# A change to a kernel

A Trainium2 kernel in Tile. Each change is traced through the code before it is run; then its result is given, and at the end why.

## The inputs

From the reference program:

~~~python
D_MODEL = 1024
BATCH = 1
SEQ = 512
DEPTH = 1
D_MIX = D_MODEL
D_ATTN = D_MIX // 2
D_LRU = D_MIX - D_ATTN
HEAD_DIM = 64
N_ATTN_HEADS = D_ATTN // HEAD_DIM
N_LRU_BLOCKS = 8
LRU_BLOCK = D_LRU // N_LRU_BLOCKS
CONV_WIDTH = 4
LRU_C = 8.0
Q_BLOCK = 128
N_GROUPS = 4
EXPERTS_PER_GROUP = 4
N_EXPERTS = N_GROUPS * EXPERTS_PER_GROUP
TOP_K_IN_GROUP = 2
D_EXPERT = D_MODEL // 2
LN_EPS = 1e-5
RMS_EPS = 1e-6
NEG_INF = -1e30
DEEPNORM_ALPHA = (2.0 * DEPTH) ** 0.25
DEEPNORM_BETA = (8.0 * DEPTH) ** -0.25
D_IN = 3 * D_ATTN + N_ATTN_HEADS + 2 * D_LRU
_first_inputs = first_inputs
_narrow_inputs = first_inputs
GRID_W = 64
CTX_LEN = 256
NA_HEADS = 8
NA_WIN_R = 8
NA_WIN_C = 16
GQA_HEADS = 8
GQA_KV_HEADS = 2
ROPE_THETA = 10000.0
N_EXPERTS_2 = 32
TOP_K = 4
D_FF = D_MODEL
SWIGLU_LIMIT = 7.0
SWIGLU_ALPHA = 1.702
EXPERT_BLOCK = 128
NORM_EPS = 1e-6
NA_WIDTH = NA_HEADS * HEAD_DIM
GQA_WIDTH = GQA_HEADS * HEAD_DIM
GQA_KV_WIDTH = GQA_KV_HEADS * HEAD_DIM
def setup_inputs(seed=0):
    out = dict(first_inputs(seed))
    for name, value in second_inputs(seed + 1).items():
        if name != "x":
            out[name + "_2"] = value
    return out
def setup_inputs(seed=0):
    import zlib
    import numpy as np
    out = dict(_drawn_inputs(seed))
    spreads = {}
    factors = {'ctx_2': 6.953,
     'c_ctx_2': 2.818,
     'b_mod_2': 8.0,
     'g_pre_mix_2': 8.0,
     'g_post_mix_2': 8.0,
     'g_pre_ffn_2': 8.0,
     'g_post_ffn_2': 28.038,
     'rpb_2': 51.382,
     'g_qnorm_2': 8.0,
     'g_knorm_2': 8.0,
     'b_router_2': 47.466,
     'b_gu_2': 43.319,
     'b_dn_2': 64.0}
    for name, (base, spread) in spreads.items():
        noise = np.random.default_rng([zlib.crc32(name.encode()), seed]).standard_normal(out[name].shape)
        drawn = base * np.exp(spread * noise) if base else spread * noise
        out[name] = __import__('jax').numpy.asarray(drawn.astype(out[name].dtype))
    for name, factor in factors.items():
        out[name] = (out[name] * factor).astype(out[name].dtype)
    return out
~~~

## The kernel

This version passes the check below. Parts that the changes do not touch are left out, as marked.

~~~python
from contextlib import ExitStack
import itertools
import numpy as np
import concourse.bass as bass
import concourse.tile as tile
from concourse import mybir
from concourse.bass import ds
from concourse.masks import make_identity
F32 = mybir.dt.float32
F32R = mybir.dt.float32r
BF = mybir.dt.bfloat16
I32 = mybir.dt.int32
U32 = mybir.dt.uint32
AF = mybir.ActivationFunctionType
OP = mybir.AluOpType
AX = mybir.AxisListType.X
# ... lines 17 to 25 stand in the diff
SPL = {2: (-11, -10.5, -10, -9.5, -9), 1: (-0.5, -0.5, -0.5, -0.5, -0.5)}
PLAN = {2: (0, 1, 2, 3, 4, 5), 1: (-4, -3, -1, 0, 1, 2)}
# ... lines 28 to 34 stand in the diff
    def run(self):
        tc = self.tc
        with ExitStack() as es:
            self.cp = es.enter_context(tc.tile_pool(name="const", bufs=1))
            self.tiny = es.enter_context(tc.tile_pool(name="tiny", bufs=4))
            self.dp = es.enter_context(tc.tile_pool(name="dram", bufs=1, space=bass.MemoryType.DRAM))
            self.pt = es.enter_context(tc.tile_pool(name="pt", bufs=2, space=bass.MemoryType.PSUM))
            self.px = es.enter_context(tc.tile_pool(name="px", bufs=2, space=bass.MemoryType.PSUM))
            self.lsm = es.enter_context(tc.tile_pool(name="lists", bufs=1))
            self.consts()
            with ExitStack() as early, ExitStack() as late:
                for f in (self.mixer1, self.moe1, self.mixer2, self.moe2):
                    if f == self.moe2:
                        early.close()
                    with ExitStack() as ps:
                        self.ps = ps
                        if f in (self.moe1, self.moe2):
                            self.pm = self.pool("pm", 4, space=bass.MemoryType.PSUM)
                        f()
                    if f == self.mixer1:
                        self.ps = late
                        self.lg = self.pool("late", 1)
                        self.ps = early
                        self.eg = self.pool("early", 1)
    def pool(self, name, bufs, **kw):
        return self.ps.enter_context(self.tc.tile_pool(name=name, bufs=bufs, reuse_waits="tile", **kw))
    def tagged(self, tags):
        pools = {g: self.pool("t" + g, 1) for g in tags}
        r = type("R", (), {})()
        r.tile = lambda shape, dt, name, tag: pools[tag].tile(shape, dt, name=name, tag=tag)
        return r
    def mm(self, out, lhsT, rhs, start, stop):
        self.nc.tensor.matmul(out, lhsT, rhs, start=start, stop=stop)
    def mm3(self, out, ah, al, bh, bl, start, stop):
        self.mm(out, ah, bh, start, False)
        self.mm(out, ah, bl, False, False)
        self.mm(out, al, bh, False, stop)
    def rings(self, n, raw, split, first=True):
        self.wn = n
        if first and raw:
            self.rw = self.pool("raw", raw)
        self.hp = self.pool("hp", split)
        self.lp = self.pool("lp", split)
        if not first:
            self.rw = self.pool("raw", raw)
    def raw(self, src, eng=None):
        t = self.rw.tile([128, self.wn], F32, name="wraw")
        if len(src.shape) == 3:
            v = t[:, :src.shape[1] * src.shape[2]].rearrange("p (k e) -> p k e", k=src.shape[1])
        else:
            v = t[:, :src.shape[1]]
        (eng or self.nc.sync).dma_start(v, src)
        return v
    def raw_halves(self, src):
        ts = [self.raw(src[:, 1024 * a:1024 * a + 1024]) for a in range(2)]
        return [t[:, 512 * a:512 * a + 512] for t in ts for a in range(2)]
    def split(self, v):
        nc = self.nc
        k, e = v.shape[1], v.shape[2]
        h = self.hp.tile([128, 1024], F32R, name="whi")[:, :k * e].rearrange("p (k e) -> p k e", k=k)
        l = self.lp.tile([128, 1024], F32R, name="wlo")[:, :k * e].rearrange("p (k e) -> p k e", k=k)
        nc.scalar.activation(h, v, AF.Copy)
        nc.vector.tensor_sub(l, v, h.bitcast(F32))
# ... lines 98 to 115 left out
    def rsqrt(self, v, n, eps, scale=1.0):
# ... lines 117 to 119 left out
        ve.tensor_scalar(y0.bitcast(I32), a.bitcast(I32), -0.5, 1597463007.0, op0=OP.mult, op1=OP.add)
# ... lines 121 to 135 left out
    def consts(self):
# ... lines 137 to 145 left out
        jp = cp.tile([128, 128], I32, name="jp")
# ... lines 147 to 151 left out
        self.slots = cp.tile([128, 128], F32, name="slots")
        nc.gpsimd.iota(self.slots, pattern=[[1, 128]], base=0, channel_multiplier=0,
# ... lines 154 to 183 left out
    def load_silu(self, srcs):
        nc, cp = self.nc, self.cp
        s32 = cp.tile([128, 8, 32], F32, name=f"s32_{len(srcs)}")
        for i, s in enumerate(srcs):
# ... lines 188 to 191 left out
            if len(srcs) == 1:
                nc.vector.tensor_copy(s32, sc[:, :, None].to_broadcast([128, 8, 32]))
            else:
                nc.vector.tensor_copy(s32[:, :, 16 * i:16 * i + 16], sc[:, :, None].to_broadcast([128, 8, 16]))
        return s32
    def mod_steps(self, w, b, s32, i, addv, dst, dctx=None, held=True):
        nc = self.nc
        wv = w.rearrange("(p k) e -> p k e", k=8)
        row = self.modp.tile([128, 512], F32, name="modb", tag="mb", bufs=1)
# ... lines 201 to 216 left out
    def mod2_steps(self, i, held=True):
# ... lines 218 to 242 left out
    def mixer1(self):
# ... lines 244 to 248 left out
        sm = self.pool("m1_small", 1)
        pm = self.pmod = self.pool("pm", 4, space=bass.MemoryType.PSUM)
        self.pmod_tag = "pm"
        def mz(src):
            v_ = wk.tile([128, 512], F32, name="mz", tag="P", bufs=7)
# ... lines 254 to 381 left out
        xg = r8.tile([128, 4, 1030], F32, name="xg", tag="B")
# ... lines 383 to 387 left out
        def gelu(b):
            gb = gbT[:, b, :]
            tt = wk.tile([128, 512], F32, name="P", bufs=7)
# ... lines 391 to 447 left out
        sel8 = [wk.tile([128, 4, 128], F32R, name="sel8", tag="PT", bufs=4)[0:8] for _ in range(2)]
        for a in range(2):
            nc.vector.tensor_copy(sel8[a], self.ident[0:8, 4 * a:4 * a + 4, None].to_broadcast([8, 4, 128]))
# ... lines 451 to 465 left out
        def att_scores(T):
# ... lines 467 to 475 left out
            for a in range(2):
# ... lines 477 to 481 left out
                p = wk.tile([128, 512], F32, name="P", bufs=7)
# ... lines 483 to 486 left out
        def att_turn(T):
            i, n = T.i, 128 * (T.i + 1)
            T.pt = []
            for a in range(2):
# ... lines 491 to 493 left out
                v_ = wk.tile([128, 4, 128], F32, name="PT", bufs=4)
                nc.scalar.activation(v_[:, 0:i + 1, :], pt[:, :n].rearrange("p (j q) -> p j q", q=128), AF.Copy)
                T.pt.append(v_)
        def att_out(T):
            i, hc = T.i, T.hc
            if hc == 0:
                o.append([wk.tile([128, 4, 128], F32R, name="oh"), wk.tile([128, 4, 128], F32R, name="ol")])
            oh, ol = o[i]
# ... lines 502 to 506 left out
            T.sq = self.tiny.tile([128, 128], F32, name="sq", bufs=2)
            nc.scalar.activation(T.sq, po[:, 0:128], AF.Square)
            nc.scalar.activation(oh[:, hc, :], po[:, 0:128], AF.Copy, scale=gat[:, hc:hc + 1])
            nc.vector.scalar_tensor_tensor(ol[:, hc, :], po[:, 0:128], gat[:, hc:hc + 1], oh[:, hc, :].bitcast(F32),
# ... lines 511 to 530 left out
        def wout(s, hf):
            es = slice(hf * 512, hf * 512 + 512)
            H, Lo = [], []
            for k0 in (0, 2):
                v_ = self.raw(w_out[s][:, k0:k0 + 2, es])
                m_ = (nc.vector if s else nc.gpsimd).tensor_mul(v_, v_, gtm[:, None, es].to_broadcast([128, 2, 512]))
# ... lines 537 to 545 left out
        z = wk.tile([128, 512], F32, name="zero", tag="P", bufs=7)
        nc.gpsimd.memset(z, 0.0)
        with self.tc.issue_after(self.last_mul.ins):
            for Y in (self.Y1, self.Y2):
                for c in range(5):
                    nc.gpsimd.dma_start(Y[c * 128:(c + 1) * 128, :].rearrange("p (a n) -> p a n", a=2),
                                        z[:, None, :].to_broadcast([128, 2, 512]))
# ... lines 553 to 570 left out
        def tail_mm(c, hf):
# ... lines 572 to 574 left out
            oh, ol = o[c]
            for b in range(4):
                self.mm3(ps, oh[:, b, :], ol[:, b, :], wa[hf][0][b], wa[hf][1][b], b == 0, b == 3)
# ... lines 578 to 644 left out
    def router(self, loads, sm, g, s):
# ... lines 646 to 660 left out
        nc.gpsimd.tensor_mul(sw, R.wr, s[:, :, None].to_broadcast([128, 8, 32]))
        nc.gpsimd.tensor_mul(R.wr, R.wr, g[:, :, None].to_broadcast([128, 8, 32]))
        nc.vector.reduce_sum(two[:, 0, :], sw.rearrange("p k e -> p e k"), axis=AX)
        nc.vector.reduce_sum(two[:, 1, :], R.wr.rearrange("p k e -> p e k"), axis=AX)
        on = sm.tile([128, 128], F32, name="onesf", tag="gg")
# ... lines 666 to 673 left out
    def logits(self, R, c, xT, r, m=None):
# ... lines 675 to 679 left out
        l4 = self.tiny.tile([128, 128], F32, name="l4", bufs=2)
# ... lines 681 to 684 left out
        if m is not None:
            d = self.tiny.tile([128, 32], F32, name="lgm", bufs=2)
# ... lines 687 to 698 left out
    def weights_of(self, E, K, xf, w, sm, tmp):
# ... lines 700 to 702 left out
        oh = tmp.rearrange("p (c k e) -> p c k e", c=4, k=K)
        nc.vector.tensor_tensor(oh, self.slots[:, None, None, 0:E].to_broadcast([128, 4, K, E]),
                                xf[:, :, 0:K, None].to_broadcast([128, 4, K, E]), op=OP.is_equal)
        nc.vector.reduce_sum(mask, oh.rearrange("p c k e -> p c e k"), axis=AX)
        nc.vector.tensor_tensor(oh, oh, w[:, :, :, None].to_broadcast([128, 4, K, E]), op=OP.mult)
        nc.vector.reduce_sum(comb, oh.rearrange("p c k e -> p c e k"), axis=AX)
        return mask, comb
    def lists(self, E, mask, comb):
        nc, sm = self.nc, self.lsm
        L = self.L = type("L", (), {})()
# ... lines 713 to 719 left out
        pc = self.px.tile([128, 512], F32, name="px")
        for c in range(4):
            self.mm(pc[:, 0:E], self.onesb, maskb[:, c, :], c == 0, c == 3)
        pos = L.pos = sm.tile([128, 4, E], F32, name="pos")
        nc.vector.scalar_tensor_tensor(pos, ps[:, 0:4 * E].rearrange("p (c e) -> p c e", c=4), 1.0, mask,
                                       op0=OP.add, op1=OP.mult)
        nc.vector.tensor_scalar(pos, pos, -1.0, None, op0=OP.add)
        L.comb = comb
        aux = L.aux = sm.tile([128, 4, E, 6], BF, name="aux")
        for c in range(4):
            nc.vector.memset(aux[:, c, :, 0:1], 128.0 * c)
        nc.vector.tensor_copy(aux[:, :, :, 1], self.pcol[:, :, None].to_broadcast([128, 4, E]))
        nc.vector.memset(aux[:, :, :, 2:3], 1.0)
        self.w3(aux[:, :, :, 3], aux[:, :, :, 4], aux[:, :, :, 5], comb, [128, 4, E])
        L.pc, L.E = pc, E
        L.cnt = sm.tile([128, E], F32, name="cnt")
        nc.vector.tensor_copy(L.cnt, pc[:, 0:E])
    def plan(self, fixed, pairs):
        nc, sm, L = self.nc, self.esm, self.L
# ... lines 739 to 742 left out
        oh = sm.tile([E, E], F32, name="plano")
        pm = sm.tile([E, E], F32, name="planm")
        kc = sm.tile([E, 2], F32, name="planc")
        io = self.slots[:, 0:E]
        ve.tensor_scalar(kr, L.cnt, 64.0, None, op0=OP.mult)
        ve.tensor_sub(kr, kr, io)
        ve.tensor_scalar(kr[:, 0:fixed], io[:, 0:fixed], -1.0, 1e6, op0=OP.mult, op1=OP.add)
        ve.tensor_mul(oh, kr[0:E, :], self.ident[0:E, 0:E])
        nc.vector.reduce_sum(kc[:, 0:1], oh, axis=AX)
        yield
        ve.tensor_scalar(oh, kr[0:E, :], kc[:, 0:1], None, op0=OP.is_gt)
        nc.vector.reduce_sum(kc[:, 1:2], oh, axis=AX)
        ve.tensor_scalar(pm, self.rank[E][0:E, :], kc[:, 1:2], None, op0=OP.is_equal)
        yield
        for src, col, k in ((L.pos, self.pcol[0:E, :], 0), (L.comb, kc[:, 1:2], 5)):
            ve.tensor_copy(T[:, 4, :], col.to_broadcast([E, 128]))
            ps = self.pt.tile([128, 512], F32, name="pt")
            for c in range(4):
                nc.tensor.transpose(ps[0:E, c * 128:c * 128 + 128], src[:, c, :], self.ident)
            nc.scalar.activation(T[:, 0:4, :], ps[0:E, :].rearrange("p (c q) -> p c q", c=4), AF.Copy)
            yield
            ps = self.pt.tile([128, 512], F32, name="pt")
            for c in range(5):
                self.mm(ps[:, c * E:c * E + E], T[:, c, :], pm if c < 4 or k == 0 else self.ident[0:E, 0:E], True, True)
            nc.scalar.activation(X[:, k:k + 5, :], ps[:, 0:5 * E].rearrange("p (c e) -> p c e", c=5), AF.Copy)
            if k == 0:
                L.ppos, L.ex, L.rk = X[:, 0:4, :], X[:, 4, :], X[:, 9, :]
                L.exi = sm.tile([1, E], I32, name="exi")
                ve.tensor_copy(L.exi, X[0:1, 4, :])
                yield
        L.paux = sm.tile([128, 4, E, 6], BF, name="paux")
        ve.tensor_copy(L.paux[:, :, :, 0:3], L.aux[:, :, :, 0:3])
        self.w3(L.paux[:, :, :, 3], L.paux[:, :, :, 4], L.paux[:, :, :, 5], X[:, 5:9, :], [128, 4, E], ve)
        L.bpos = sm.tile([128, len(pairs), 4], F32, name="bpos")
        for j, p in enumerate(pairs):
            ve.tensor_scalar(L.bpos[:, j, :], L.ppos[:, :, p], -128.0, None, op0=OP.add)
    def overflow(self, fixed, pairs, fewer):
        nc, sm, L = self.nc, self.esm, self.L
        E, cnt, pos = L.E, L.cnt, L.pos
        nb = sm.tile([128, E], F32, name="nb")
        tmp = sm.tile([128, E], F32, name="nbt")
        pr = sm.tile([128, E], F32, name="nbp")
        nc.vector.tensor_scalar(pr, L.rk, fixed + len(pairs) - 0.5, 64.0, op0=OP.is_lt, op1=OP.mult)
        nc.vector.memset(pr[:, 0:fixed], 0.0)
        nc.vector.tensor_scalar(pr, pr, 128.0, None, op0=OP.add)
        for i in range(len(fewer)):
            nc.vector.tensor_scalar(nb, L.rk, E - sum(fewer[i:]) - 0.5, -32.0, op0=OP.is_gt, op1=OP.mult)
            nc.vector.tensor_add(pr, pr, nb)
        nc.vector.tensor_sub(tmp, cnt, pr)
        nc.vector.tensor_scalar(nb, tmp, 0.0, None, op0=OP.is_gt)
        for lim in (128.0, 256.0, 384.0):
            nc.vector.scalar_tensor_tensor(nb, tmp, lim, nb, op0=OP.is_gt, op1=OP.add)
        one = sm.tile([128, E], F32, name="onesE")
        nc.vector.memset(one, 1.0)
        L.end = sm.tile([128, E], F32, name="ovend")
        nc.vector.tensor_tensor_scan(L.end, one, nb, 0.0, op0=OP.mult, op1=OP.add)
        nc.vector.tensor_sub(tmp, L.end, nb)
        ov = L.ov = sm.tile([128, 4, E], F32, name="ov")
        ge = sm.tile([128, 4, E], F32, name="ovge")
        nc.vector.tensor_tensor(ge, pos, pr[:, None, :].to_broadcast([128, 4, E]), op=OP.is_ge)
        nc.vector.scalar_tensor_tensor(tmp, tmp, 128.0, pr, op0=OP.mult, op1=OP.subtract)
        nc.vector.tensor_tensor(ov, pos, tmp[:, None, :].to_broadcast([128, 4, E]), op=OP.add)
        nc.vector.scalar_tensor_tensor(ov, ov, 1.0, ge, op0=OP.add, op1=OP.mult)
        nc.vector.tensor_scalar(ov, ov, -1.0, None, op0=OP.add)
    def w3(self, h, m, l, w, shape, eng=None):
        ve, sm = eng or self.nc.vector, self.lsm
        r = sm.tile(shape, F32, name="w3r" + str(len(shape)))
        ve.tensor_copy(h, w)
# ... lines 811 to 820 stand in the diff
        for c in range(4):
            self.mm(ps[0:oh.shape[2], 0:6], oh[:, c, :], auxcol(c), c == 0, c == 3)
        return ps
    def list_end(self, ps, n=128):
        nc, sm = self.nc, self.esm
        sb = sm.tile([128, 6], F32, name="slsb", bufs=2)[0:n]
        nc.vector.tensor_copy(sb, ps[0:n, 0:6])
        ig = sm.tile([128, 1], I32, name="ig", bufs=4)[0:n]
        isc = sm.tile([128, 1], I32, name="isc", bufs=6)[0:n]
        f = sm.tile([128, 2], F32, name="slf", bufs=2)[0:n]
        w = sm.tile([128, 1], F32, name="slw", bufs=6)[0:n]
        nc.vector.tensor_add(f[:, 0:1], sb[:, 0:1], sb[:, 1:2])
        nc.vector.tensor_copy(ig, f[:, 0:1])
        nc.vector.tensor_scalar(f[:, 1:2], sb[:, 2:3], self.ntrash[0:n], self.trash[0:n], op0=OP.mult, op1=OP.add)
# ... lines 835 to 842 stand in the diff
        low = self.slot_pools(range(self.nraw - 2))
        if nh == 2:
            self.esm = self.pool("e_small", 1)
        self.rings(2048, 0, self.nsplit)
        if nh == 1:
            self.esm = self.pool("e_small", 1)
        self.ex = self.pool("e_x", 2)
        self.ea = self.pool("e_a", 2)
        high = self.slot_pools(range(self.nraw - 2, self.nraw))
        slots = (low + high)
        it = itertools.cycle([slots[i] for i in order])
        self.rw = type("R", (), {})()
        self.rw.tile = lambda shape, dt, name: next(it).tile(shape, dt, name=name)
    def slot_pools(self, r):
        return [self.pool(f"raw{i}", 1) for i in r]
    def mm_block(self, B, ps, xh, xl, h, l, start, stop):
        if not B.dual:
            self.mm3(ps, xh, xl, h, l, start, stop)
        elif stop:
            self.mm(ps[0:64], xh[:, 0:64], l, False, False)
            self.mm(ps, xh, h, False, True)
        else:
            self.mm(ps, xh, h, start, False)
            self.mm(ps[0:64], xh[:, 0:64], l, False, False)
    def x_gather(self, B):
        B.xg = self.ex.tile([128, 1024], F32, name="xg")
        self.nc.gpsimd.indirect_dma_start(out=B.xg[0:B.n, :], out_offset=None, in_=self.U,
                                          in_offset=bass.IndirectOffsetOnAxis(ap=B.ig[:, :1], axis=0))
    def x_turn(self, B, h2):
        n = B.n
        if h2 == 0:
            B.xh = self.ex.tile([128, 8, 128], F32R, name="xh", bufs=3)
            B.xl = None if B.dual or B.col else self.ex.tile([128, 8, 128], F32R, name="xl", bufs=2)
            if B.col:
                B.xf = B.xh.bitcast(F32)
        B.xt = self.pt.tile([128, 512], F32, name="pt")
        for k in range(4):
            self.nc.tensor.transpose(B.xt[:, k * n:k * n + n], B.xg[0:n, 4 * h2 + k:1024:8], self.ident[0:n, 0:n])
    def x_split(self, B, h2):
        nc = self.nc
        d, n = slice(4 * h2, 4 * h2 + 4), B.n
        pv = B.xt[:, 0:4 * n].rearrange("p (k q) -> p k q", k=4)
        if B.col:
            nc.scalar.activation(B.xf[:, d, 0:n], pv, AF.Copy)
            return
        nc.scalar.activation(B.xh[:, d, 0:n], pv, AF.Copy)
        lo = B.xh[:, d, n:2 * n] if B.dual else B.xl[:, d, 0:n]
        nc.vector.tensor_sub(lo, pv, B.xh[:, d, 0:n].bitcast(F32))
    def mm_gu(self, B, hf, kk, s, w, q):
        h, l = w
        if kk == 0 and q == 0:
            B.pg[hf, s] = self.pm.tile([128, 512], F32, name="pm")[0:B.m]
            if B.bias and not B.dual:
                B.bias("gu", B.pg[hf, s], s, hf, True)
        for k in range(2):
            j = 4 * kk + 2 * q + k
            self.mm_block(B, B.pg[hf, s], B.xh[:, j, 0:B.m], B.xl and B.xl[:, j, 0:B.n], h[:, k, :], l[:, k, :],
                          j == 0 and (B.dual or not B.bias), j == 7)
            if B.bias and B.dual and j == 0:
                B.bias("gu", B.pg[hf, s][0:64], s, hf, False)
    def col_gu(self, B, kk, gv, uv, q):
        n = B.n
# ... lines 905 to 969 left out
    def row_turn(self, B):
        m = 2 * B.n
        B.at = self.pt.tile([128, 512], F32, name="pt")[:, 0:4 * m]
        for j in range(4):
            self.nc.tensor.transpose(B.at[:, j * m:j * m + m], B.b[:, j:512:4], self.ident[0:m, 0:m])
    def row_split(self, B):
        m = 2 * B.n
        ah = self.ea.tile([128, 4, 128], F32R, name="ah").bitcast(F32)[:, :, 0:m]
        self.nc.scalar.activation(ah, B.at.rearrange("p (k q) -> p k q", k=4), AF.Copy, scale=1.0 / 1.702)
        B.ah = [ah[:, :, 0:B.n], ah[:, :, B.n:m]]
# ... lines 980 to 1005 left out
    def act_turn(self, B, hf):
        n = B.n
        B.at = self.pt.tile([128, 512], F32, name="pt")[:, 0:4 * n]
        for j in range(4):
            self.nc.tensor.transpose(B.at[:, j * n:j * n + n], B.b[:, j:512:4], self.ident[0:n, 0:n])
    def act_split(self, B, hf):
        nc, ea = self.nc, self.ea
        ah = ea.tile([128, 4, 128], F32R, name="ah")[:, :, 0:B.m]
        if B.col:
            B.ah[hf] = ah.bitcast(F32)
            nc.scalar.activation(B.ah[hf], B.at.rearrange("p (k q) -> p k q", k=4), AF.Copy)
            return
        al = ah[:, :, 64:128] if B.dual else ea.tile([128, 4, 128], F32R, name="al")[:, :, 0:B.n]
        B.ah[hf], B.al[hf] = ah, al
        ah = ah[:, :, 0:B.n]
        pv = B.at.rearrange("p (k q) -> p k q", k=4)
# ... lines 1022 to 1044 left out
    def y_scatter(self, B):
        nc = self.nc
        o = self.ea.tile([128, 1024], F32, name="eo", bufs=self.neo)[0:B.n]
# ... lines 1048 to 1059 left out
        nc.gpsimd.indirect_dma_start(out=self.Y[:, :], out_offset=bass.IndirectOffsetOnAxis(ap=B.isc[:, :1], axis=0),
                                     in_=o, in_offset=None, compute_op=OP.add)
    def new_block(self, bias, second=False, n=128, dual=False, col=False):
        B = type("B", (), {})()
        B.bias, B.second, B.n, B.pg, B.ah, B.al = bias, second, n, {}, {}, {}
        B.dual, B.col, B.m = dual, col, 128 if dual else n
        return B
    def expert(self, sl, src, nh, bias):
        B = self.new_block(bias)
        B.ig, B.isc, B.w = sl
        self.x_gather(B)
        for h2 in range(2):
            self.x_turn(B, h2)
            self.x_split(B, h2)
        for hf in range(nh):
# ... lines 1075 to 1080 left out
                self.act(B, hf, st)
            self.act_turn(B, hf)
            self.act_split(B, hf)
            for jj in range(2):
                v = self.raw(src("dn", 0, hf, jj))
                for q in range(2):
                    self.mm_dn(B, hf, jj, self.split(v[:, q:q + 1, :]), q, hf == nh - 1)
        self.y_scatter(B)
    def extra_state(self, E):
        nc, sm, L = self.nc, self.esm, self.L
        le = sm.tile([128, E], F32, name="le")
        ef = sm.tile([128, 1], F32, name="ef", bufs=2)
        ei = sm.tile([1, 1], I32, name="ei", bufs=2)
        nc.vector.tensor_scalar(le, L.end, L.js, None, op0=OP.is_le)
        nc.vector.reduce_sum(ef, le, axis=AX)
        nc.vector.tensor_scalar(ef, ef, float(E - 1), None, op0=OP.min)
        nc.vector.tensor_copy(ei, ef[0:1, :])
        nc.vector.tensor_scalar(L.js, L.js, 1.0, None, op0=OP.add)
        ev = nc.values_load(ei[0:1, 0:1], engines=[ET.SP], min_val=0, max_val=E - 1)
        inr = sm.tile([128, 4, E], F32, name="inr")
        pe = sm.tile([128, 4, E], F32, name="pe")
        pc = sm.tile([128, 4], F32, name="pce", bufs=2)
        wc = sm.tile([128, 4], F32, name="wce")
        nc.vector.tensor_scalar(inr, L.ov, 127.5, None, op0=OP.is_lt)
        nc.vector.scalar_tensor_tensor(pe, L.ov, 1.0, inr, op0=OP.add, op1=OP.mult)
        nc.vector.reduce_max(pc, pe, axis=AX)
        nc.vector.tensor_scalar(pc, pc, -1.0, None, op0=OP.add)
        nc.vector.tensor_scalar(pe, pe, 0.5, None, op0=OP.is_gt)
        nc.vector.tensor_mul(pe, pe, L.comb)
        nc.vector.reduce_sum(wc, pe, axis=AX)
        nc.vector.tensor_scalar(L.ov, L.ov, -128.0, None, op0=OP.add)
        ax = sm.tile([128, 4, 6], BF, name="axe", bufs=2)
        nc.vector.tensor_copy(ax, L.aux[:, :, 0, :])
        self.w3(ax[:, :, 3], ax[:, :, 4], ax[:, :, 5], wc, [128, 4])
        return ev, ef, pc, ax
    def experts(self, E, src_of, nh, bias_of, extra=(), after=None):
        L = self.L
        nc, tc = self.nc, self.tc
        fixed, pairs, lead = FIXED[nh], PAIRS[nh], LEAD[nh]
        size = {b: 96 - 32 * i for i, c in enumerate(SLOTS[nh]) for b in c}
        L.js = self.lsm.tile([128, 1], F32, name="jst")
        nc.vector.memset(L.js, 0.0)
        places = [[self.new_block(None, a > 0, 64 if a else size.get(b, 128), a > 0, {64: 2, 32: 4}.get(size.get(b), 0))
                   for a in range(2 if b in pairs else 1)] for b in range(E)]
        rows = [nh == 2 and places[b][0].col > 0 for b in range(E)]
        src = {}
        seq = []
        for b in range(E + 1):
            if b < E:
                seq += [(b, "gu", 0, kk, s) for kk in range(2) for s in range(2)]
            if b:
                seq += [(b - 1, "dn", hf, 0, jj) for hf in range(0 if rows[b - 1] else nh - 1, nh) for jj in range(2)]
            if nh == 2 and b < E:
                seq += [(b, "gu", 1, kk, s) for kk in range(2) for s in range(2)]
                if not rows[b]:
                    seq += [(b, "dn", 0, 0, jj) for jj in range(2)]
        hooks = {}
        def at(step, f, *a):
            hooks.setdefault(step, []).append((f, a))
        def prep(b, B):
            if bias_of and not B.bias:
                f = bias_of(b) if b < fixed else bias_of(None, L.ex[:, b:b + 1], B.col)
# ... lines 1143 to 1155 stand in the diff
            B.ig, B.isc, B.w = self.list_end(B.ls, B.n)
        plan = self.plan(fixed, pairs)
        for i in PLAN[nh]:
            at(i, next, plan, None)
        at((36, 110)[nh - 1], self.overflow, fixed, pairs, [len(c) for c in SLOTS[nh]])
        for i in (list(range(6, 24)) + list(range(24, 90, 2))) if extra else ():
            at(i, next, extra, None)
        where = {}
        for i, c in enumerate(seq):
            where.setdefault(c[:3], []).append(i)
        for b in range(E):
            s0 = where[b, "gu", 0][0]
            for B in places[b][::-1]:
                two = len(places[b]) > 1
                o = 2 * nh if B.second else 0
                for i, f in enumerate(((prep, b, B), (prep2, B), (prep3, B), (self.x_gather, B))):
                    at(max(s0 - lead[i] - o, PLAN[nh][-1] + 1 + i if b >= fixed else -99), *f)
                for h2 in range(2):
                    i = max(s0 - lead[4 + h2] - o, PLAN[nh][-1] + 5 + h2 if b >= fixed else -99)
                    at(i, self.x_turn, B, h2)
                    at(i + 0.5, self.x_split, B, h2)
            if rows[b]:
                B, end = places[b][0], where[b, "gu", 1][-1]
                for i, f in enumerate(((self.row_act, B, 0), (self.row_act, B, 1), (self.row_turn, B),
                                       (self.row_split, B))):
                    at(end + 1 if b == E - 1 else end + (1, 2, 4, 4.5)[i], *f)
                at(where[b, "dn", 1][-1] + 2, self.y_scatter, B)
                continue
            for B in places[b]:
                o = int(B.second)
                for hf in range(nh):
                    end, dn = where[b, "gu", hf][-1], where[b, "dn", hf][0]
                    if dn == end + 3:
                        for i, f in enumerate(((self.act, B, hf, 0), (self.act, B, hf, 1), (self.act_turn, B, hf),
                                               (self.act_split, B, hf))):
                            at(end + 1 + (min(i, 2) if b == E - 1 else i) / 2, *f)
                        continue
                    at(end + (1 if two and hf else 2 + o), self.act, B, hf, 0)
                    at(end + 3 + o, self.act, B, hf, 1)
                    at(min(end + 5 + o, dn - 1), self.act_turn, B, hf)
                    at(min(end + 5.5 + o, dn - 0.5), self.act_split, B, hf)
                at(where[b, "dn", nh - 1][-1] + ((4, 1)[nh - 1] if B.second else 2), self.y_scatter, B)
        raws, ws = {}, {}
        ahead, nraw = self.nsplit - 1, self.nraw
        def load(i, eng=None):
            if i < len(seq):
                b, what, hf, kk, s = seq[i]
                if b not in src:
                    src[b] = src_of(b if b < fixed else
                                    nc.values_load(L.exi[0:1, b:b + 1], engines=[ET.SP], min_val=0, max_val=E - 1))
                if what == "dn":
                    v = src[b]("dn", 0, hf, s)
                else:
                    v = src[b]("row", 0, 0, 4 * hf + 2 * kk + s) if rows[b] else src[b]("gu", s, hf, kk)
                raws[i] = self.raw(v, eng)
        done, nxt = set(), [nraw]
        def free(*cs):
            done.update(cs)
            while nxt[0] - nraw in done:
                load(nxt[0])
                nxt[0] += 1
        def spl(m):
            i, q = m // 2, m % 2
            if i < len(seq) and not places[seq[i][0]][0].col:
                n = raws[i].shape[1] // 2
                ws[m] = self.split(raws[i][:, n * q:n * q + n, :])
                if q == 1:
                    del raws[i]
                    free(i)
        for i in range(AHEAD[nh]):
            load(i)
        for i in range(AHEAD[nh], nraw):
            at(BEHIND[nh][i - nraw], load, i, nc.gpsimd)
        for m in range(ahead):
            at(SPL[nh][m], spl, m)
        held, last = [], where[E - 1, "gu", nh - 1][-1]
        with tc.manual_schedule():
            for i in range(int(min(hooks)), max(len(seq), int(max(hooks)) + 1)):
                for q in range(2):
                    for f, a in hooks.get(i + q / 2, ()):
                        f(*a)
                    if i < 0:
                        continue
                    held.append(2 * i + q + ahead)
                    while held and not (nh == 2 and i == last):
                        spl(held.pop(0))
                    if i < len(seq):
                        b, what, hf, kk, s = seq[i]
                        B = places[b][0]
                        if rows[b]:
                            if q == 0 and what == "gu":
                                self.row_gu(B, 4 * hf + 2 * kk + s, raws.pop(i))
                            elif q == 0:
                                self.row_dn(B, hf, s, raws.pop(i), hf == 1)
                            else:
                                free(i)
                            continue
                        if B.col:
                            if what == "gu" and s == 1:
                                self.col_gu(B, kk, raws[i - 1], raws[i], q)
                            elif what == "dn" and q == 0:
                                self.row_dn(B, 0, s, raws[i], True)
                            if q == 1 and (what == "dn" or s == 1):
                                free(*((i,) if what == "dn" else (i - 1, i)))
                            continue
                        w = ws.pop(2 * i + q)
                        for B in places[b]:
                            if what == "gu":
                                self.mm_gu(B, hf, kk, s, w, q)
                            else:
                                self.mm_dn(B, hf, s, w, q, hf == nh - 1)
        if after:
            after()
        nli = self.lsm.tile([1, 1], I32, name="nlefti")
        nc.vector.tensor_copy(nli, L.end[0:1, E - 1:E])
# ... lines 1271 to 1277 stand in the diff
        g8 = sm.tile([128, 4, 8], F32, name="g8")
        nc.vector.memset(g8, NEG)
        nc.vector.tensor_copy(g8[:, :, 0:4], lg[:, :, 0:4])
        gm, gx = self.top8(g8, sm, "g")
        d = sm.tile([128, 4, 4], F32, name="gd")
        gw = sm.tile([128, 4, 1], F32, name="gw")
        nc.vector.tensor_tensor(d, g8[:, :, 0:4], gm[:, :, 0:1].to_broadcast([128, 4, 4]), op=OP.subtract)
        nc.scalar.activation(d, d, AF.Exp)
        nc.vector.reduce_sum(gw[:, :, 0], d, axis=AX)
        nc.vector.reciprocal(gw, gw)
        nc.vector.tensor_tensor(d, self.slots[:, None, 0:4].to_broadcast([128, 4, 4]),
                                gx[:, :, 0:1].to_broadcast([128, 4, 4]), op=OP.is_equal)
        nc.vector.tensor_scalar(d, d, -NEG, NEG, op0=OP.mult, op1=OP.add)
        sel = sm.tile([128, 4, 16], F32, name="sel")
        for c in range(4):
            nc.vector.tensor_tensor(sel[:, c, :].rearrange("p (g e) -> p g e", g=4),
                                    lg[:, c, 16:32].rearrange("p (g e) -> p g e", g=4),
                                    d[:, c, :, None].to_broadcast([128, 4, 4]), op=OP.add)
        em, ex = self.top8(sel, sm, "e")
        w = sm.tile([128, 4, 2], F32, name="ew")
        e2 = sm.tile([128, 4, 1], F32, name="e2")
        s2 = sm.tile([128, 4, 1], F32, name="s2")
        nc.vector.tensor_sub(e2, em[:, :, 1:2], em[:, :, 0:1])
        nc.scalar.activation(e2, e2, AF.Exp)
        nc.vector.tensor_scalar(s2, e2, 1.0, None, op0=OP.add)
        nc.vector.reciprocal(s2, s2)
        nc.vector.tensor_mul(w[:, :, 0:1], s2, gw)
        nc.vector.tensor_mul(w[:, :, 1:2], w[:, :, 0:1], e2)
        mask, comb = self.weights_of(16, 2, ex, w, self.lsm, sm.tile([128, 128], F32, name="ohk"))
        self.lists(16, mask, comb)
    def moe1(self):
        t = self.t
        self.moe_pools(1)
        wg = t["w_e_gate"][0]
        wu = t["w_e_up"][0]
        wd = t["w_e_down"][0]
        def src_of(e):
            def src(what, s, hf, kk):
                w = (wg, wu)[s] if what == "gu" else wd
                w = w[e] if isinstance(e, int) else w[ds(e, 1)].rearrange("a r c -> (a r) c")
                if what == "gu":
                    return w.rearrange("(p k) f -> p k f", k=8)[:, 4 * kk:4 * kk + 4, :]
                return w.rearrange("(p j) d -> p j d", j=4)[:, 2 * kk:2 * kk + 2, :]
            return src
        self.U, self.Y = self.U1, self.Y1
        self.experts(16, src_of, 1, None, self.ctx_steps(), self.ctx_load)
    def ctx_steps(self):
        nc, t, eg = self.nc, self.t, self.eg
        V = self.V = type("V", (), {})()
        h1 = eg.tile([128, 2, 1024], F32, name="rows1", tag="H1")
        h2 = eg.tile([128, 2, 1024], F32, name="rows3", tag="H2")
        V.rows = [h1[:, 0, :], h1[:, 1, :], h2[:, 0, :]]
        y = V.y = h2[:, 1, :]
        nc.gpsimd.dma_start(y, t["ctx_2"][0][0:128, :])
        yield
        for nm, src, i in (("gsc", self.mod2, 1), ("sh1", self.mod2, 0), ("gcx", self.modc, 1), ("scx", self.modc, 0),
                           ("gpm", t["g_pre_mix_2"], 0)):
            setattr(V, nm, self.col(src, i, nm))
            yield
        for d, src in zip(V.rows, (self.dap(self.mod1, 5 * 1024, [[1, 1024]]), self.dap(t["ln2_g"], 0, [[1, 1024]]),
                                   self.dap(t["ln2_b"], 0, [[1, 1024]]))):
            self.bcast_row(d, src)
# ... lines 1340 to 1370 left out
        return [p.tile(shape, F32, name=name + str(i), tag="F") for i, p in enumerate((self.lg, self.eg))]
# ... lines 1372 to 1385 left out
    def mixer2(self):
        nc, t = self.nc, self.t
        self.rings(1024, 4, 4)
        sm = self.pool("m2_small", 1)
# ... lines 1390 to 1396 left out
        def w4t(name, *shape):
# ... lines 1398 to 1401 left out
            ax = " ".join("abcd"[:len(shape)])
            return v.rearrange(f"p ({ax}) -> p {ax}", **dict(zip("abcd", shape[:-1])))
# ... lines 1404 to 1439 left out
        def headnorm(src, H, scale=1.0):
            q = w4t("hn", 2, H * 64)
            nc.scalar.activation(q, src, AF.Square)
            s = self.tiny.tile([128, 8], F32, name="hns", bufs=2)[:, 0:2 * H]
            nc.vector.reduce_sum(s, q.rearrange("p c (h e) -> p (c h) e", h=H), axis=AX)
            return self.rsqrt(s, 2 * H, 1e-6 * scale, scale / 64).rearrange("p (c h) -> p c h", c=2)
        def rotated(src, H, tab, cc):
# ... lines 1447 to 1449 left out
            nc.vector.tensor_tensor(a, sv, tb[:, :, 0, None, :].to_broadcast([128, 2, H, 64]), op=OP.mult)
            for o in range(0, 64, 32):
                for d, s_ in ((o, o + 16), (o + 16, o)):
                    nc.vector.tensor_tensor(b[:, :, :, d:d + 16], sv[:, :, :, s_:s_ + 16],
                                            tb[:, :, 1, None, d:d + 16].to_broadcast([128, 2, H, 16]), op=OP.mult)
# ... lines 1455 to 1470 left out
        def kb_ctx(raws):
# ... lines 1472 to 1475 left out
            nc.vector.tensor_tensor(a, ps[:, :, 0:128].rearrange("p c (h e) -> p c h e", h=2),
                                    r[:, :, :, None].to_broadcast([128, 2, 2, 64]), op=OP.mult)
            for d in range(2):
                nc.vector.tensor_tensor(kr[:, :, :, d, :].rearrange("p c h e -> p (c h) e"),
                                        a.rearrange("p c h e -> p (c h) e"),
                                        gk[:, None, :].to_broadcast([128, 4, 64]), op=OP.mult)
            kturn(2, kr)
        def kb_main(W, cc):
# ... lines 1484 to 1487 left out
            for d in range(2):
                nc.vector.tensor_tensor(kr[:, :, :, d, :].rearrange("p c h e -> p (c h) e"),
                                        a.rearrange("p c h e -> p (c h) e"),
                                        r.rearrange("p c h -> p (c h)")[:, :, None].to_broadcast([128, 4, 64]), op=OP.mult)
            kturn(cc, kr)
        def qb_main(W, kv, cc):
# ... lines 1494 to 1497 left out
            nc.vector.tensor_tensor(d, a.rearrange("p c h e -> p (c h) e")[:, :, None, :].to_broadcast([128, 8, 2, 64]),
                                    r.rearrange("p c h -> p (c h)")[:, :, None, None].to_broadcast([128, 8, 2, 64]),
# ... lines 1500 to 1547 left out
        nc.gpsimd.tensor_mul(ck, rope, gg[:, 1, None, :, :].to_broadcast([128, 4, 2, 64]))
        nc.gpsimd.tensor_mul(rope, rope, gg[:, 0, None, :, :].to_broadcast([128, 4, 2, 64]))
# ... lines 1550 to 1595 left out
        oh = eg.tile([128, 4, 512], F32R, name="obh", tag="H1")
        ol = eg.tile([128, 4, 512], F32R, name="obl", tag="H2")
        KB[0][0] = (oh[:, 2, :], ol[:, 2, :])
# ... lines 1599 to 1633 left out
        def soft(S, n, nm, sign):
            su = self.tiny.tile([128, 1], F32, name="su")
            ri = self.tiny.tile([128, 1], F32, name="ri")
            P = pp.tile([128, 768], F32, name="P", tag="P", bufs=3)
# ... lines 1638 to 1641 left out
        def turn(P, n):
            PT = pp.tile([128, 6, 128], F32, name="PT", tag="PT", bufs=2)
# ... lines 1644 to 1672 left out
        def g_out(T):
# ... lines 1674 to 1678 left out
            put(oh[:, 2 * kv + jj, :], ol[:, 2 * kv + jj, :], slice(c * 128, c * 128 + 128), po[:, 0:128])
# ... lines 1680 to 1705 left out
        def n_scores(T):
# ... lines 1707 to 1723 left out
            for a in range(2):
                self.mm(S[:, a, 0:256], self.identb, mkb[:, g, None, :].to_broadcast([128, 8, 32]), False, True)
# ... lines 1726 to 1756 left out
        def branch(br, W, b):
            ps = px.tile([128, 512], F32, name="px")
            bs = slice(b * 128, b * 128 + 128)
            for k in range(4):
                h, l = (oh[:, k, :], ol[:, k, :]) if br else QA(k)
# ... lines 1762 to 1794 left out
        def biases():
            V.bias = self.lg.tile([128, 1536], F32R, name="biasr", tag="F")
            for j in range(3):
                src, n = (t["b_gu_2"][0][:, 512 * j:], 1024) if j < 2 else (t["b_dn_2"][0], 512)
                bs, raw = slice(512 * j, 512 * j + 512), pp.tile([128, 768], F32, name="P", tag="P", bufs=3)[:, 0:512]
# ... lines 1800 to 1900 left out
        nc.vector.tensor_tensor(w, em[:, :, 0:4], em[:, :, 0:1].to_broadcast([128, 4, 4]), op=OP.subtract)
# ... lines 1902 to 1904 left out
        nc.vector.tensor_tensor(w, w, s.to_broadcast([128, 4, 4]), op=OP.mult)
        mask, comb = self.weights_of(32, 4, ex, w, self.lsm, w4t("ohk", 512))
        self.lists(32, mask, comb)
    def moe2(self):
# ... lines 1909 to 1933 left out
        def bias_of(e, ef=None, col=0):
            s_ = self.esm.tile([128, 2, 128], F32R, name="bsel", bufs=4)
            for s in range(2):
                nc.gpsimd.tensor_scalar(s_[:, s, 0:64 if col else 128],
                                        ehalf[:, s:s + 1].to_broadcast([128, 64 if col else 128]),
                                        float(e) if ef is None else ef, None, op0=OP.is_equal)
# ... lines 1940 to 1946 left out
        def after():
            rows.append(self.ea.tile([128, 1024], F32, name="eo", bufs=self.neo))
# ... lines 1949 to 1952 left out
        vs = [self.rw.tile([128, self.wn], F32, name="wraw") for _ in range(4)]
        ys, qs = [v[:, 0:1024] for v in vs], [v[:, 1024:2048] for v in vs]
        d = self.rw.tile([128, self.wn], F32, name="wraw")
# ... lines 1956 to 1981 left out
def _host(inputs):
    pos = np.arange(512)
    freqs = np.float32(10000.0) ** (-np.arange(16, dtype=np.float32) / np.float32(16))
    ang = np.stack([(pos // 64).astype(np.float32)[:, None] * freqs,
                    (pos % 64).astype(np.float32)[:, None] * freqs], 1)
# ... lines 1987 to 1999 left out
    for nh, E, o in ((2, 32, 0), (1, 16, 32)):
        first = tuple(range(FIXED[nh])) + PAIRS[nh]
        fewer = sum(SLOTS[nh], ())
# ... lines 2003 to 2021 left out
~~~

## The check

Each version is built for the chip and then run in the instruction-level simulator with its race detector on. The run must end, and the outputs must be finite and agree with the reference within bounds. A version can fail by a data race, a semaphore race, a deadlock, NaN or inf, wrong values, a read of memory that it has not written, or a refusal by the build. The simulator fills memory that was never written with NaN and refuses most reads of bytes that still belong to an earlier tile. Tile gives a tile its slot at its first write; tiles of one tag take their slots in the order in which the code first writes them, while other ready work may be reordered; a deadlock over slots is found when the kernel is built.

## Change 1, to the kernel above

~~~diff
--- before.py
+++ after.py
@@ -17,9 +17,9 @@
 ET = mybir.EngineType
 ALPHA = 2.0 ** 0.25
 NEG = -1e30
-LEAD = {2: (17, 14, 13, 12, 4, 2), 1: (15, 12, 11, 10, 5, 2)}
+LEAD = {2: (17, 14, 13, 12, 4, 2), 1: (18, 15, 13, 12, 4, 2)}
 FIXED = {2: 2, 1: 2}
-PAIRS = {2: (7, 16), 1: (4, 10)}
+PAIRS = {2: (7, 16), 1: (4, 7)}
 RAW = {2: (7, 8, 1, 3, 0, 4, 5, 6, 2), 1: (0, 1, 2, 3, 4, 5, 6)}
 AHEAD = {2: 6, 1: 4}
 BEHIND = {2: (-11, -11, -11), 1: (-6, -6, -6, -6)}
@@ -28,7 +28,7 @@
 SLOTS = {2: ((3, 5, 10, 14, 19, 21, 23, 26),
              (4, 6, 11, 13, 15, 20, 22, 25, 29, 30),
              (2, 8, 9, 17, 18, 24, 28, 31)),
-         1: ((6, 8, 12, 14, 15), (5, 9), (2, 3, 7, 11))}
+         1: ((9, 10, 13, 14, 15), (6, 11), (2, 3, 5, 8))}
 class Kern:
     def __init__(self, tc, t, out):
         self.tc, self.nc, self.t, self.out = tc, tc.nc, t, out
@@ -811,10 +811,10 @@
         ve.tensor_sub(r, w, h)
         ve.tensor_copy(m, r)
         ve.tensor_sub(l, r, m)
-    def list_hot(self, poscol, eng=None, n=128):
+    def list_hot(self, pos, n=128):
         oh = self.esm.tile([128, 4, 128], BF, name="oh", bufs=2)[:, :, 0:n]
-        for c in range(4):
-            (eng or self.nc.gpsimd).tensor_scalar(oh[:, c, :], self.slots[:, 0:n], poscol(c), None, op0=OP.is_equal)
+        self.nc.vector.tensor_tensor(oh, self.slots[:, None, 0:n].to_broadcast([128, 4, n]),
+                                     pos.to_broadcast([128, 4, n]), op=OP.is_equal)
         return oh
     def list_sum(self, oh, auxcol):
         ps = self.pt.tile([128, 512], F32, name="pt")
@@ -835,8 +835,8 @@
         nc.vector.tensor_add(isc, f[:, 0:1], f[:, 1:2])
         nc.vector.reduce_sum(w, sb[:, 3:6], axis=AX)
         return ig, isc, w
-    def slot_list(self, poscol, auxcol):
-        return self.list_end(self.list_sum(self.list_hot(poscol), auxcol))
+    def slot_list(self, pos, auxcol):
+        return self.list_end(self.list_sum(self.list_hot(pos), auxcol))
     def moe_pools(self, nh):
         self.nraw, self.nsplit, self.neo = (7, 9)[nh - 1], 6, nh
         order = RAW[nh]
@@ -1143,13 +1143,13 @@
                 for A in places[b]:
                     A.bias = f
             if b < fixed:
-                pos, B.aux = (lambda c: L.pos[:, c, b:b + 1]), (lambda c: L.aux[:, c, b, :])
+                pos, B.aux = L.pos[:, :, b:b + 1], (lambda c: L.aux[:, c, b, :])
             elif B.second:
                 j = pairs.index(b)
-                pos, B.aux = (lambda c: L.bpos[:, j, c:c + 1]), (lambda c: L.paux[:, c, b, :])
+                pos, B.aux = L.bpos[:, j, :, None], (lambda c: L.paux[:, c, b, :])
             else:
-                pos, B.aux = (lambda c: L.ppos[:, c, b:b + 1]), (lambda c: L.paux[:, c, b, :])
-            B.oh = self.list_hot(pos, nc.vector if b < fixed else nc.gpsimd, B.n)
+                pos, B.aux = L.ppos[:, :, b:b + 1], (lambda c: L.paux[:, c, b, :])
+            B.oh = self.list_hot(pos, B.n)
         def prep2(B):
             B.ls = self.list_sum(B.oh, B.aux)
         def prep3(B):
@@ -1271,7 +1271,7 @@
         nv = nc.values_load(nli[0:1, 0:1], min_val=0, max_val=48)
         with tc.For_i(0, nv, 1):
             ev, ef, pc, ax = self.extra_state(E)
-            sl = self.slot_list(lambda c: pc[:, c:c + 1], lambda c: ax[:, c, :])
+            sl = self.slot_list(pc[:, :, None], lambda c: ax[:, c, :])
             self.expert(sl, src_of(ev), nh, bias_of(None, ef) if bias_of else None)
     def route1(self, lg, sm):
         nc, t = self.nc, self.t
~~~

### Trace

1. The diff, hunk by hunk.
   - `LEAD[1]` goes from (15,12,11,10,5,2) to (18,15,13,12,4,2). This moves prep, prep2, prep3, gather and turn steps of moe1, and so the lifetimes of tags oh, ig, isc, slw, xg and pt.
   - `PAIRS[1]` goes from (4,10) to (4,7), moving a second block.
   - `SLOTS[1]` is a new assignment of sizes 96/64/32.
   - `list_hot` replaces four tensor_scalar calls by one vector tensor_tensor. Its operands are slots [128,4,n] and pos broadcast to [128,4,n], and oh is BF with bufs=2.
   - `slot_list` renames its argument.
   - `prep` passes [128,4,1] views of L.pos, L.bpos and L.ppos, and the engine is now always vector.
   - The For_i body passes `pc[:, :, None]`.

2. Are the slot tables complete? Fixed is 0,1 and the pairs are 4,7. The fewer list is 9,10,13,14,15,6,11,2,3,5,8, which is 11 distinct numbers. With 12 left at 128 the total is 16. The lengths stay 5,2,4, so `overflow` uses the same thresholds. Neither pair member is in SLOTS, so its first block has n=128 and col=0. The tables agree.

3. Are the new operands legal? `L.pos[:, :, b:b+1]` is [128,4,1]. `L.ppos` is X[:,0:4,:], which gives [128,4,1]. `L.bpos[:, j, :, None]` is [128,4,1], and `pc[:, :, None]` is [128,4,1]. Each broadcasts to [128,4,n]. Both inputs are SBUF tensors starting at partition 0, so there is no quadrant mismatch. The Is_equal results 0/1 are exact in BF. The values match the former per-c compare, and this closes.

4. moe1 step numbers. `seq` puts gu of b=0 at 0..3 and gu of b≥1 at 6b-2..6b+1. It puts dn of b at 6b+8, 6b+9 for b<15 (b=0: 8,9). So s0 is 4, 10, 16, 22, 28, 34, 40, 46 for b=1..8. `PLAN[1][-1]` is 2, so b≥2 has floors 3,4,5,6,7,8.

5. Does oh (bufs=2) overflow at the start? b=2 preps at max(-8,3)=3, b=3 at max(-2,3)=3, and the second block of 4 at max(2,3)=3. Three oh writes come in step 3, while the first reader is `list_sum` at step 4. The third vector write must wait for a PE matmul issued later. PE reaches step 4 with splits m=6,7, issued at steps 0 and 1, and pt was last used at step 2 and read by 2.5. No PE work up to the list_sum of b=2 needs vector work behind the third oh. Taken per engine, the wait ends.

6. Does isc (bufs=6) hold out? `list_end` writes isc on vector at prep3, and `y_scatter` reads it through `B.isc` on the Pool queue at dn's last step +2 (first block, 6b+11) or +4 (second). Allocations by step:
   - b0 and b1 early; b2 at max(-3,5)=5; b3 at max(3,5)=5.
   - 4-second at 22-13-2=7; 4-first at 9.
   - b5 at 15; b6 at 21.
   - 7-second at 40-13-2=25; 7-first at 27.

   Scatters fall at b0 11, b1 17, b2 23, b3 29, 4-first 35, 4-second 37. At step 27 the live tiles are b3, 4-second, 4-first, b5, b6 and 7-second, which is six. The tile of 7-first is the seventh. Its `tensor_add(isc, ...)` must wait for y_scatter(b3), which the code issues at step 29.

7. The old numbers as a comparison: b7 was no pair and its prep3 stood at 40-11=29. There y_scatter(b3) at 29 was registered first (smaller b), so the sixth slot was free. The block 10-first at 58-11=47 met y_scatter(b6) at 47, registered first. The old table just fits, and the new one is short by one tile for two steps.

8. A write waiting for a later line need not be fatal (step 5), so is there a cycle? On Pool, which works in order, y_scatter(b3) at 29 stands behind the gather of 7-first at 40-12=28. That gather needs ig of 7-first, copied on vector before isc, so this part is available. It also needs an xg slot of 2.

9. xg at step 28: b5's last x_turn was at 28-2=26, so it is free. b6 was gathered at 22 and is last read by x_turn h2=1 at 34-2=32. 7-second was gathered at 26 and is last read at 40-2-2=36. Both slots are taken. The gather waits for x_turn(b6,1), a PE transpose of step 32. The older code also had such a gather ahead of a release (s0-10 against s0-8), which by itself only holds Pool.

10. Can PE reach step 32? b8 has s0=46, so prep is at 28 and prep2 at 31. `list_sum(B.oh, ...)` on PE at step 31 reads oh of b8. That oh is written by `self.nc.vector.tensor_tensor(oh, ...)` at step 28, behind the isc write of step 27 on the same vector queue. The Trainium skill's page on TensorE says matmuls start and complete in program order, and its PSUM page calls the VectorE queue strict FIFO. So PE cannot pass step 31.

11. The circle: isc(7-first) on vector, step 27, waits for y_scatter(b3) on Pool. That stands behind gather(7-first), which waits for x_turn(b6,1) on PE, step 32. That stands behind list_sum(b8), step 31, which waits for oh(b8) on vector, step 28, behind the isc write. `with tc.manual_schedule()` holds the listed order, so nothing can be brought forward. The w tag slw, also bufs=6 with the same lifetime, has the same shortage; the lines of y_scatter that read it are left out and are not needed for the circle.

12. ig (bufs=4): at 27 the live ones are only 7-second (gather 26, done in order) and its own, so there is room. The extra-loop path has one block at a time, and pc lives on until oh is built, so no trouble there.

13. Weighing: values, shapes and tables are sound, and no unordered access appears, since Tile orders the new reads. The certain fault is the seventh isc tile at step 27 with six slots, closed into a cycle through Pool and PE. It does not depend on timing. The forecast is that the build finds a deadlock over slots.

Verdict before the run: it deadlocks (chance of passing: 8 in 100).

### Result

The version deadlocked.

~~~text
DeadlockException: Deadlock detected!
Tile aux_11961 (needed by I-11962, InstMemset from kernel.py::730) is waiting for a slot of tag 'aux' (without tag= or offset=, a tile's tag is its name) of pool 'lists' (bufs=1); all of that tag's slots are held by aux_3393.
Tile jst_12046 (needed by I-12047, InstMemset from kernel.py::1122) is waiting for a slot of tag 'jst' (without tag= or offset=, a tile's tag is its name) of pool 'lists' (bufs=1); all of that tag's slots are held by jst_3466.
Tile isc_4476 (needed by I-4482, InstTensorTensor from kernel.py::835) is waiting for a slot of tag 'isc' (without tag= or offset=, a tile's tag is its name) of pool 'e_small' (bufs=6); all of that tag's slots are held by isc_3795, isc_3881, isc_3960, isc_4106, isc_4242, isc_4404.
Tile xg_4526 (needed by I-4529, InstDMACopy from kernel.py::869) is waiting for a slot of tag 'xg' (without tag= or offset=, a tile's tag is its name) of pool 'e_x' (bufs=2); all of that tag's slots are held by xg_4280, xg_4459.
Tile bt0_8542 (needed by I-8544, InstDMACopy from kernel.py::1611) is waiting for a slot of tag 'F' of pool 'late' (bufs=1); all of that tag's slots are held by ctx0_4321.
Tile bt1_8543 (needed by I-8560, InstDMACopy from kernel.py::1611) is waiting for a slot of tag 'F' of pool 'early' (bufs=1); all of that tag's slots are held by ctx1_4322.
Tile wraw_4607 (needed by I-4608, InstDMACopy from kernel.py::86) is waiting for a slot of tag 'wraw' (without tag= or offset=, a tile's tag is its name) of pool 'raw2' (bufs=1); all of that tag's slots are held by wraw_4276.
If the tiles on a line above must be live at the same time, raise bufs= for their tag or give some of them another tag.
  line 2018, in kernel: with _tile.TileContext(nc) as tc:
~~~

## Trying a fix

Steps 6 and 11 found this: isc_4476 (kernel.py::835, six holders) is 7-first's tile, and xg_4526 (kernel.py::869) its gather. A seventh slot breaks the circle and keeps the new LEAD. Step 11's slw shares the shortage and likely needs seven too.

~~~diff
--- before.py
+++ after.py
@@ -827,7 +827,7 @@
         nc.vector.tensor_copy(sb, ps[0:n, 0:6])
         ig = sm.tile([128, 1], I32, name="ig", bufs=4)[0:n]
-        isc = sm.tile([128, 1], I32, name="isc", bufs=6)[0:n]
+        isc = sm.tile([128, 1], I32, name="isc", bufs=7)[0:n]
         f = sm.tile([128, 2], F32, name="slf", bufs=2)[0:n]
-        w = sm.tile([128, 1], F32, name="slw", bufs=6)[0:n]
+        w = sm.tile([128, 1], F32, name="slw", bufs=7)[0:n]
         nc.vector.tensor_add(f[:, 0:1], sb[:, 0:1], sb[:, 1:2])
         nc.vector.tensor_copy(ig, f[:, 0:1])
~~~

Seven slots cover step 27; block 8 at step 33 reuses block 3's, whose scatter at 29 can run once the transpose of step 32 frees xg. Two small slots add little space. The remaining risk is Pool, held from 28 to 32 behind that gather: a left-out act or context line there could feed PE. Passing is likelier than not. Chance of passing: 77 in 100.

The patched version passed the check.

The run confirms that seven slots suffice for `isc`; the patched version was not run on a chip. It cures the fault and keeps every line of the change, at the cost of one more slot for each of two small tags. Whether `slw` needed its seventh slot is not shown: both tags were raised at once, the message names only `isc`, and the lines of `y_scatter` that would read `slw` are left out. The forecast's Pool risk was a guess at left-out lines, and no deadlock came of it; the gather at 28 still waits for the transpose of 32.

## Why change 1 failed

The rule is Tile's: a tile's first write needs a free slot of its tag, and a slot is freed by the old tile's last use. A shortage is fatal when that use cannot run before the waiting write; here `manual_schedule` keeps it behind that write through the queues of Pool, PE and the vector engine. Before the change, with `prep3` at s0-11 and pairs 4 and 10, no more than five `isc` tiles were live at once in the listed order.

On a chip. The build stops while the instructions are being ordered, so no program exists and nothing reaches a chip.

The trace in hindsight. Step 6 decided it, and steps 8 to 11 closed the circle; the message shows six `isc` holders and two `xg` holders, as counted, though it does not name their blocks. Step 7 is false in its reason: "registered first (smaller b), so the sixth slot was free". At 29 in the old tables only blocks 3, 4-second, 4-first, 5 and 6 were live, five tiles, so a sixth slot was free for block 7 even without that release; likewise 10-first at 47, with 6, 7, 8, 9 and 10-second live. Its "The old table just fits" is false as well: in the listed order, where the release of a step comes before the new tile, the old table needs five slots at most and has one to spare. Its "short by one tile for two steps" is also incomplete: with six slots the new table is short again from 33, `prep3` of block 8, with 4-second, 4-first, 5, 6, 7-second and 7-first live, until 4-first scatters at 35. The seventh slot covers that place too. Step 5's three `oh` writes in step 3 do no harm: the patched version passed with `oh` still at two slots.

To carry over. When list-building steps move earlier or a two-part block moves closer to another, recount for each tag the live tiles from first write to last use. Where the count exceeds `bufs`, follow whether the release stands behind that write, on the same queue or through the order and the waits of other engines.
